# Transformer layer with indexed top-k attention, layer normalisation and a gated feed-forward

A Trainium2 kernel in raw Bass, and a series of changes to it. Each change is traced through the code, then its result is given.

The kernel runs one layer for 256 tokens, held as two blocks of 128: input projection, index scores with top-k selection, 16 heads of attention, output projection, a normalisation, a gated feed-forward of 22 tiles and a second normalisation. SP loads weights through the rings `raw_in` and `raw`; ACT copies each piece to a high part and DVE (or Pool, for four pieces) subtracts it to form a low part, so that PE forms each product with these weights from three float32r matmuls. PE accumulates in the four banks of `acc` and uses the four banks of `tp` for transposes, attention and the final shift. Residuals, statistics and normalisation run on DVE, table functions on ACT, and masks, constants and part of the softmax scaling on Pool. Every order between engines comes from explicit semaphores and counted waits.

## The inputs

The reference program's inputs, by name, type and shape:

~~~text
x: float32 [1, 256, 2048]
l0_w_in: float32 [2048, 848]
l0_q_norm: float32 [512]
l0_kv_norm: float32 [256]
l0_w_uq: float32 [512, 2048]
l0_w_qidx: float32 [512, 1024]
l0_w_uk: float32 [16, 128, 256]
l0_w_uv: float32 [16, 256, 128]
l0_w_out: float32 [2048, 2048]
l0_ln1_g: float32 [2048]
l0_ln1_b: float32 [2048]
l0_ffn_gate: float32 [2048, 5632]
l0_ffn_up: float32 [2048, 5632]
l0_ffn_down: float32 [5632, 2048]
l0_ln2_g: float32 [2048]
l0_ln2_b: float32 [2048]
l1_w_in: float32 [2048, 6160]
l1_w_gk_up: float32 [16, 1024]
l1_b_gk: float32 [1024]
l1_head_norm: float32 [512]
l1_w_out: float32 [2048, 2048]
l1_ln1_g: float32 [2048]
l1_ln1_b: float32 [2048]
l1_ffn_gate: float32 [2048, 5632]
l1_ffn_up: float32 [2048, 5632]
l1_ffn_down: float32 [5632, 2048]
l1_ln2_g: float32 [2048]
l1_ln2_b: float32 [2048]
~~~

## The kernel

This version passes the check below. Parts that the changes do not touch are left out, as marked.

~~~python
from contextlib import ExitStack
import numpy as np
import concourse.bass as bass
from concourse import mybir
F32 = mybir.dt.float32
F32R = mybir.dt.float32r
ACT = mybir.ActivationFunctionType
ALU = mybir.AluOpType
AX = mybir.AxisListType
P = 128
D = 2048
S = 256
TOK = S // P
KD = D // P
Q_RANK = 512
KV_RANK = 256
IDX_DIM = 64
IDX_HEADS = 16
HEADS = 16
HD = 128
TOPK = min(256, S // 4)
FFN = 5632
KF = FFN // P
ALPHA = 2.0 ** 0.25
EPS = 1e-5
ATTN_SCALE = HD ** -0.5
IDX_SCALE = (IDX_HEADS ** -0.5) * (IDX_DIM ** -0.5)
W_IN = Q_RANK + KV_RANK + IDX_DIM + IDX_HEADS
KQ = Q_RANK // P
KV = KV_RANK // P
GH = 4
GROUPS = HEADS // GH
KEYS = S + P
MASKED = 1e30
NOT_CAUSAL = -3.0e38
TAKEN = -3.4e38
NOT_TAKEN = -3.2e38
RAW_ELEMS = 2048
HALF = RAW_ELEMS // 2
RING = 4
IN_COLS = S + W_IN
IN_SLOTS = 7
IN_RING = 3
IN_HELD = 6
IN_CUT = S + Q_RANK
TWO_PARTS = 4
IN_SPLITS = KD + TWO_PARTS
WARM = 5
TURN_AT = 2
TURN_OUT = (4, 5, 6, 7)
R_QIDX = IN_SPLITS // 2
R_GROUP = 12
R_OUT = R_GROUP + 2 * GROUPS
R_FFN = R_OUT + KD
R_DOWN = R_FFN + 2 * KF
POOL_NORM = HEADS - GH
EARLY = 6
TILE_AFTER = (6, 10)
PIECE_OF = {s: s + EARLY for s in range(4 * GROUPS - EARLY)}
MORE = range(2 * R_GROUP + 4, 2 * R_GROUP + 8)
SPLIT_OF = {s: 2 * R_GROUP + 10 + s for s in range(10)}
SPLIT_OF.update({13: 2 * R_OUT + 4, 15: 2 * R_OUT + 5, 17: 2 * R_OUT + 6, 18: 2 * R_OUT + 7})
RELU = 3
CHUNKS = D // 512
LAST_PARTS = ((0, 0, 512), (1, 0, 512), (2, 0, 256), (2, 256, 512))
GC = 512
COL_GROUPS = D // GC
OUT_K = HALF // GC
OUT_HALVES = KD // OUT_K
DOWN_K = (2, 1) * 4 + (2, 2) * 8
DOWN_BLOCKS = len(DOWN_K) // 2
DOWN_K0 = tuple(sum(DOWN_K[:h]) for h in range(len(DOWN_K)))
HELD = len(DOWN_K) - 2 * RING
M_PIECE = (1, 1, 2, 2)
M_PER_GROUP = sum(M_PIECE)
M_GROUP = 4
M_OUT = M_GROUP + GROUPS * M_PER_GROUP
M_DOWN = M_OUT + COL_GROUPS
def first_bank(s):
    g, j = divmod(s, 4)
    return M_GROUP + M_PER_GROUP * g + sum(M_PIECE[:j])
FC = 2 * P
TILES = FFN // FC
TILE_HALVES = KD // 2
GU_EARLY = 5
T1_CHUNKS = (2, 3, 0, 1)
T1_HALVES = (4, 5, 6, 7, 0, 1, 2, 3)
USED_FFN = KD - 1 + (OUT_HALVES - 1) * COL_GROUPS
USED_DOWN = USED_FFN + 3 + (TILE_HALVES - 1) * (TILES - 1)
AFTER_IN = {R_QIDX: IN_SPLITS - 3, R_QIDX + 1: IN_SPLITS - 2, R_QIDX + 2: IN_SPLITS, R_QIDX + 3: IN_SPLITS}
def in_parts(k):
    if k < TWO_PARTS:
        return (2 * k, 0, IN_CUT), (2 * k + 1, IN_CUT, IN_COLS)
    return ((k + TWO_PARTS, 0, IN_COLS),)
def fills(r):
    return (r - R_QIDX) // RING + 1
def layer_kernel(nc, a):
    ctx = ExitStack()
    with ctx:
        def sb(name, shape, dt=F32):
            return ctx.enter_context(nc.sbuf_tensor(name, shape, dt))
        def sem(name):
            return ctx.enter_context(nc.semaphore(name))
# ... lines 104 to 107 left out
        act_t = sb("act_t", [P, KD, 2, S], F32R)
        base_r = nc.sbuf_base
        hid_t = sb("hid_t", [P, KF, 2, S], F32R)
        xn = sb("xn", [P, TOK, D])
        ident = sb("ident", [P, P])
        diag = sb("diag", [P, P])
        sig = sb("sig", [P, TOK, FC])
        hid = sb("hid", [P, TOK, FC])
        turned = sb("turned", [P, 2, S])
        stats = sb("stats", [P, TOK, COL_GROUPS * 6])
        small = sb("small", [P, 28])
        def at(base):
            offset = [base]
            def place(name, shape, dt=F32):
                t = nc.alloc_sbuf_tensor_at(name, shape, dt, offset=offset[0])
                offset[0] += int(np.prod(shape[1:])) * 4
                return t
            return place
        place = at(base_a)
# ... lines 127 to 159 left out
        PROJ = Q_RANK + KV_RANK + 2 * IDX_DIM + IDX_HEADS
        proj = place("proj", [P, TOK, PROJ])
        cq_t = place("cq_t", [P, KQ, 2, S], F32R)
        ckv_t = place("ckv_t", [P, KV, 2, S], F32R)
        kidx_t = place("kidx_t", [P, S])
        qidx_t = place("qidx_t", [P, IDX_HEADS * IDX_DIM // P, S])
        sq = place("sq", [P, Q_RANK])
        not_causal = place("not_causal", [P, KEYS])
        masked = place("masked", [P, P])
        rms_g = place("rms_g", [P, KQ + KV])
        ln1_rows = at(base_r + (KF * 2 * S - 2 * D) * 4)("ln1_rows", [P, 2, D])
        place = at(base_a)
        ln2_rows = place("ln2_rows", [P, 2, D])
        neg_ident = place("neg_ident", [P, P])
        ident_r = place("ident_r", [P, P], F32R)
        b_hi = place("b_hi", [P, (CHUNKS - 1) * 512], F32R)
        b_lo = place("b_lo", [P, (CHUNKS - 1) * 512], F32R)
        ssq = small[:, 0:4]
        rms_v = small[:, 4:8]
        rstd4 = small[:, 8:12]
        rms_r = small[:, 24:28]
        mean_var = small[:, 12:16]
        eps = small[:, 16:17]
        ln_s = small[:, 18:20]
        ln_r = small[:, 20:22]
        table_in = sb("table_in", [P, 2])
        row_min = sb("row_min", [P, 2, TOK])
        row_sum = sb("row_sum", [P, 2, TOK])
        row_inv = sb("row_inv", [P, 2, TOK])
        acc = ctx.enter_context(nc.psum_tensor("acc", [P, 4, 512], F32))
        tp = ctx.enter_context(nc.psum_tensor("tp", [P, 4, 512], F32))
        raw_full = [sem(f"raw_full{i}") for i in range(RING)]
        in_first = sem("in_first")
        in_full = [sem(f"in_full{i}") for i in range(IN_SLOTS)]
        warm_set = sem("warm_set")
        table_set = sem("table_set")
# ... lines 196 to 209 left out
        proj_q0_done = sem("proj_q0_done")
        proj_q1_done = sem("proj_q1_done")
        proj_t = sem("proj_t")
        c_hi = sem("c_hi")
        c_lo = sem("c_lo")
        in_q_full = sem("in_q_full")
        in_kv_full = sem("in_kv_full")
        acc_full = sem("acc_full")
        acc_t0_full = sem("acc_t0_full")
        taken = sem("taken")
        logits_full = sem("logits_full")
        relu_done = sem("relu_done")
        score_step = sem("score_step")
        mask_set = sem("mask_set")
        mask_done = sem("mask_done")
        top_step = sem("top_step")
        bias_raw = sem("bias_raw")
        bias_done = sem("bias_done")
        qk_full = sem("qk_full")
# ... lines 229 to 236 left out
        o_hi = sem("o_hi")
        o_lo = sem("o_lo")
        res_done = sem("res_done")
        stat_done = sem("stat_done")
        aggr_done = sem("aggr_done")
        eps_set = sem("eps_set")
        sqrt_done = sem("sqrt_done")
        diag_done = sem("diag_done")
        shift_full = sem("shift_full")
        ident_hi = sem("ident_hi")
        row_hi = sem("row_hi")
        row_lo = sem("row_lo")
        y_gained = sem("y_gained")
        rstd_done = sem("rstd_done")
        x1_scaled = sem("x1_scaled")
        x1_done = sem("x1_done")
        xt_full = sem("xt_full")
        xt_hi = sem("xt_hi")
        xt_lo = sem("xt_lo")
        out_begun = sem("out_begun")
        ffn_full = sem("ffn_full")
# ... lines 258 to 268 left out
        def flat(name):
            return a[name].rearrange("n p e -> (n p) e")
        w_out_rows, w_gu_rows, w_down_rows = flat("w_out"), flat("w_gu"), flat("w_down")
        def used_out(g, h):
            n = OUT_HALVES - 1
            return (pe_used, KD - 1 + n * g + h + 1) if h < n else (acc_full, M_OUT + g + 1)
        def used_ffn(i, h):
            n = TILE_HALVES - 1
            return (pe_used, USED_FFN + 3 + n * (i - 1) + h + 1) if h < n else (ffn_full, i + 1)
        def hid_of(i, x):
            tile = hid_flat[:, bass.ds(i * 4 * S, 4 * S)].rearrange("p (c x s) -> p c x s", c=2, x=2)
            return tile[:, :, x, :]
        def used_down(g, h):
            n = len(DOWN_K) - 1
            return (pe_used, USED_DOWN + n * g + h + 1) if h < n else (acc_full, M_DOWN + g + 1)
        def split_place(v):
            return (more_hi, more_lo) if v in MORE else (w_hi, w_lo)
        def before_split(v):
            if v < 2 * R_QIDX + RING or v in MORE:
                return None
            return used_static(v - RING if v - RING not in MORE else v - 2 * RING)
        values = (v_a[:, 0, :, :], v_a[:, 1, :, :], v_b)
        def used_static(v):
            if v < 2 * R_GROUP:
                return acc_full, v - 2 * R_QIDX + 1
            if v < 2 * R_OUT:
                return acc_full, first_bank(v - 2 * R_GROUP + 1)
            return used_out(*divmod(v - 2 * R_OUT, OUT_HALVES))
        @block.sync
        def _(sp):
            def load(r, slot, dst_elems, src):
                sp.wait_ge(lo_done, AFTER_IN.get(r, 2 * r - 6) if isinstance(r, int) else 2 * r - 6)
                sp.dma_start(raw[:, slot, 0:dst_elems], src).then_inc(raw_full[slot], 16)
            sp.dma_start(raw_in[:, 0, 0:IN_CUT], a["x_w"][0][:, 0:IN_CUT]).then_inc(in_first, 16)
            sp.dma_start(raw_in[:, 0, IN_CUT:IN_COLS], a["x_w"][0][:, IN_CUT:IN_COLS]).then_inc(in_full[0], 16)
            for k in range(1, KD):
                if k >= IN_SLOTS:
                    sp.wait_ge(lo_done, in_parts(k - IN_SLOTS)[-1][0] + 1)
                sp.dma_start(raw_in[:, k % IN_SLOTS, :], a["x_w"][k]).then_inc(in_full[k % IN_SLOTS], 16)
            def rows(dst, first, full):
                for n in range(2):
                    row = a["ln_rows"][first + n:first + n + 1, :].broadcast_to([P, D])
                    sp.dma_start(dst[:, n, :], row).then_inc(full, 16)
            for n in range(2):
                load(R_QIDX + n, (R_QIDX + n) % RING, RAW_ELEMS, a["w_qidx"][n])
            for g in range(GROUPS):
                r = R_GROUP + 2 * g
                load(r, r % RING, RAW_ELEMS, a["w_uq"][g])
                load(r + 1, (r + 1) % RING, RAW_ELEMS, a["w_ukv"][g])
                if g == 0:
                    sp.dma_start(xn[:], a["x"].rearrange("(t p) d -> p t d", p=P)).then_inc(xn_full, 16)
            with sp.Fori(0, COL_GROUPS) as g:
                for j in range(RING):
                    load(R_OUT + RING * g + j, j, RAW_ELEMS,
                         w_out_rows[bass.ds(g * P, P), j * RAW_ELEMS:(j + 1) * RAW_ELEMS])
            sp.wait_ge(pv_full, HEADS)
            rows(ln1_rows, 0, ln1_rows_full)
            with sp.Fori(0, TILES) as i:
                for j in range(RING):
                    load(R_FFN + RING * i + j, j, RAW_ELEMS,
                         w_gu_rows[bass.ds(i * P, P), j * RAW_ELEMS:(j + 1) * RAW_ELEMS])
            def load_down(g, b):
                k0, k1 = DOWN_K0[2 * b], DOWN_K0[2 * b] + DOWN_K[2 * b] + DOWN_K[2 * b + 1]
                load(R_DOWN + DOWN_BLOCKS * g + b, b % RING, (k1 - k0) * GC,
                     w_down_rows[bass.ds(g * P, P), k0 * GC:k1 * GC])
            for b in range(RING):
                load_down(0, b)
            sp.wait_ge(ffn_full, TILES)
            rows(ln2_rows, 2, ln2_rows_full)
            for b in range(RING, DOWN_BLOCKS):
                load_down(0, b)
            with sp.Fori(1, COL_GROUPS) as g:
                for b in range(DOWN_BLOCKS):
                    load_down(g, b)
            def store(n, t, c, c0=0, c1=512):
                sp.wait_ge(y_done, n)
                sp.dma_start(a["out"][t * P:(t + 1) * P, c * 512 + c0:c * 512 + c1],
                             xn[:, t, c * 512 + c0:c * 512 + c1]).then_inc(out_done, 16)
            for c in range(CHUNKS):
                store(c + 1, 0, c)
            store(CHUNKS + 1, 1, CHUNKS - 1)
            for n, (c, c0, c1) in enumerate(LAST_PARTS):
                store(CHUNKS + 2 + n, 1, c, c0, c1)
            sp.wait_ge(out_done, 16 * (CHUNKS + 1 + len(LAST_PARTS)))
        @block.scalar
        def _(act):
            def load_table(func):
                act.activation(table_in[:, 1:2], table_in[:, 0:1], func)
# ... lines 357 to 380 left out
            def take(m, dst):
                act.wait_ge(acc_full, m + 1)
                src = acc[:, m % 4, :]
                if len(dst.shape) == 3:
                    src = src.rearrange("p (n s) -> p n s", s=S)
                act.activation(dst, src, ACT.Copy).then_inc(taken, 1)
            def take_qidx(m):
                take(m, qidx_t[:, 2 * m:2 * m + 2, :])
# ... lines 389 to 403 left out
            def square(n, src, width):
                if n > 0:
                    act.wait_ge(ssq_done, n)
                act.activation(sq[:, 0:width], src, ACT.Square,
                               accum_out=ssq[:, n:n + 1]).then_inc(ssq_done, 1)
# ... lines 409 to 428 left out
            def c_hi_step(n):
                act.wait_ge(proj_t, n + 1)
                dst = cq_t[:, n, 0, :] if n < KQ else ckv_t[:, n - KQ, 0, :]
                act.activation(dst, tp[:, n % 4, (n // 4) * S:(n // 4 + 1) * S], ACT.Copy,
                               scale=rms_g[:, n:n + 1]).then_inc(c_hi, 1)
# ... lines 434 to 471 left out
            for s in range(HEADS + 4):
                if s >= 4:
                    act.wait_ge(pv_full, s - 3)
                    act.activation(o_t[:, s - 4, 0, :], tp[:, 3, 0:S], ACT.Copy).then_inc(o_hi, 1)
                if 3 <= s < HEADS + 3:
                    act.wait_ge(pt_full, s - 2)
                    act.activation(prob_t[:, (s - 3) % 2, :], tp[:, 2, 0:KEYS], ACT.Copy).then_inc(pt_done, 1)
                if s < HEADS:
                    for t in range(TOK):
# ... lines 481 to 487 left out
                if s in SPLIT_OF:
                    hi_static(SPLIT_OF[s])
            def hi_loop(used, raw_count, half, slot, n=HALF, first=None):
                first = half * n if first is None else first
                if half == 0:
                    act.wait_ge(raw_full[slot], 16 * raw_count)
                act.wait_ge(*used)
                act.activation(w_hi[:, (2 * slot + half) % RING, 0:n], raw[:, slot, first:first + n],
                               ACT.Copy).then_inc(hi_done, 1)
            def out_half(h, g):
                hi_loop(used_out(g, h - 4) if h >= 4 else used_out(g - 1, h + 4), fills(R_OUT + h // 2) + g,
                        h % 2, h // 2)
            with act.Fori(1, COL_GROUPS - 1) as g:
                for h in range(OUT_HALVES):
                    out_half(h, g)
            def hi_static_to(dst, used, r, half):
                if half == 0:
                    act.wait_ge(raw_full[r % RING], 16 * fills(r))
                if used is not None:
                    act.wait_ge(*used)
                act.activation(dst, raw[:, r % RING, half * HALF:(half + 1) * HALF], ACT.Copy).then_inc(hi_done, 1)
            for h in range(OUT_HALVES):
                r = R_OUT + RING * (COL_GROUPS - 1) + h // 2
                if h < RING:
                    hi_static_to(out_hi[:, h, :], None, r, h % 2)
                else:
                    hi_static_to(w_hi[:, h - RING, :], used_out(COL_GROUPS - 2, h), r, h % 2)
            for j in range(GU_EARLY):
                hi_static_to(gu_hi[:, j, :], None, R_FFN + j // 2, j % 2)
            def sqrt_step(t, n):
                act.wait_ge(aggr_done, n)
                act.activation(ln_s[:, t:t + 1], mean_var[:, 2 * t + 1:2 * t + 2], ACT.Sqrt,
                               bias=eps).then_inc(sqrt_done, 1)
            def turned_hi(t, n):
                c = T1_CHUNKS[n] if t == 1 else n
                act.wait_ge(xt_full, CHUNKS * t + n + 1)
                src = tp[:, c, :].rearrange("p (k s) -> p k s", s=P)
                act.activation(act_t[:, 4 * c:4 * c + 4, 0, t * P:(t + 1) * P], src, ACT.Copy).then_inc(xt_hi, 1)
            def late_hi(h):
                hi_static_to(w_hi[:, h % RING, :], used_out(COL_GROUPS - 1, h), R_FFN + h // 2, h % 2)
            act.wait_ge(eps_set, 1)
            load_table(ACT.Sqrt)
            sqrt_step(0, 1)
            turned_hi(0, 0)
            turned_hi(0, 1)
            turned_hi(0, 2)
            late_hi(5)
            turned_hi(0, 3)
            late_hi(6)
            late_hi(7)
# ... lines 538 to 540 left out
            def silu_step(i, c):
                act.wait_ge(ffn_full, i + 1)
                act.activation(sig[:], acc[:, 2 * c:2 * c + 2, 0:FC], ACT.Silu).then_inc(ffn_sig, 1)
            def hid_hi(i):
                act.wait_ge(ffn_turned, i + 1)
                act.activation(hid_of(i, 0), turned[:], ACT.Copy).then_inc(ffn_hi, 1)
            def ffn_tile(i, c):
                for h in range(TILE_HALVES):
# ... lines 549 to 555 left out
            with act.Fori(1, TILES // 2) as i:
                ffn_tile(2 * i, 0)
                ffn_tile(2 * i + 1, 1)
            def down_half(h, g):
                n = len(DOWN_K)
                used = used_down(g, h - 4) if h >= 4 else \
                    used_ffn(TILES - 1, h + 4) if isinstance(g, int) and g == 0 else used_down(g - 1, h + n - 4)
                hi_loop(used, fills(R_DOWN + h // 2) + DOWN_BLOCKS // RING * g, h % 2, h // 2 % RING,
                        n=DOWN_K[h] * GC, first=h % 2 * HALF)
            for h in range(len(DOWN_K)):
                down_half(h, 0)
                if h == 3:
                    silu_step(TILES - 1, 1)
                if h == 6:
                    hid_hi(TILES - 1)
            with act.Fori(1, COL_GROUPS - 1) as g:
                for h in range(len(DOWN_K)):
                    down_half(h, g)
            act.wait_ge(ln2_rows_full, 32)
            act.activation(ident_r[:], ident[:], ACT.Copy).then_inc(ident_hi, 1)
            act.activation(b_hi[:], ln2_rows[:, 1, 0:(CHUNKS - 1) * 512], ACT.Copy).then_inc(row_hi, 1)
            for h in range(HELD + RING):
                down_half(h, COL_GROUPS - 1)
            for h in range(HELD + RING, len(DOWN_K)):
                if h % 2 == 0:
                    act.wait_ge(raw_full[h // 2 % RING],
                                16 * fills(R_DOWN + DOWN_BLOCKS * (COL_GROUPS - 1) + h // 2))
                act.activation(down_hi[:, h - HELD - RING, 0:DOWN_K[h] * GC],
                               raw[:, h // 2 % RING, h % 2 * HALF:h % 2 * HALF + DOWN_K[h] * GC],
                               ACT.Copy).then_inc(hi_done, 1)
            load_table(ACT.Sqrt)
            sqrt_step(0, 3)
            sqrt_step(1, 4)
        @block.vector
        def _(dve):
            dve.memset(sig[:], 0.0).then_inc(warm_set, 1)
            def lo_in(k):
                for v, c0, c1 in in_parts(k):
# ... lines 594 to 596 left out
                    else:
                        n = k - KD + IN_HELD
                        hi_, lo_ = held_hi[:, n, c0:c1], held_lo[:, n, c0:c1]
                    dve.tensor_tensor(lo_, raw_in[:, k % IN_SLOTS, c0:c1], hi_, ALU.subtract).then_inc(lo_done, 1)
            def lo_static(v):
                r, half = divmod(v, 2)
                dve.wait_ge(hi_done, v + 1)
                dve.tensor_tensor(w_lo[:, v % RING, :], raw[:, r % RING, half * HALF:(half + 1) * HALF],
                                  w_hi[:, v % RING, :], ALU.subtract).then_inc(lo_done, 1)
            for k in range(KD):
                lo_in(k)
            for half in range(2):
                lo_static(2 * R_QIDX + half)
            def rms_chain(n, width):
                cols = slice(TOK * n, TOK * n + TOK)
                mean, root, inv = rstd4[:, cols], rms_v[:, cols], rms_r[:, cols]
                dve.wait_ge(ssq_done, TOK * n + TOK)
                dve.tensor_scalar(mean, ssq[:, cols], 1.0 / width, EPS, ALU.mult, ALU.add).then_inc(rms_var, 1)
                dve.wait_ge(rms_sqrt, n + 1)
                dve.reciprocal(inv, root).then_inc(rms_inv, 1)
                dve.wait_ge(rms_inv, 4 * n + 1)
                dve.tensor_tensor(root, inv, inv, ALU.mult).then_inc(rms_inv, 1)
                dve.wait_ge(rms_inv, 4 * n + 2)
                dve.scalar_tensor_tensor(out=root, in0=root, scalar=-0.5, in1=mean, op0=ALU.mult,
                                         op1=ALU.mult).then_inc(rms_inv, 1)
                dve.wait_ge(rms_inv, 4 * n + 3)
                dve.scalar_tensor_tensor(out=mean, in0=root, scalar=1.5, in1=inv, op0=ALU.add,
                                         op1=ALU.mult).then_inc(rms_inv, 1)
                dve.wait_ge(rms_inv, 4 * n + 4)
            def c_lo_step(n):
# ... lines 627 to 629 left out
                dve.scalar_tensor_tensor(out=lo_, in0=tp[:, n % 4, (n // 4) * S:(n // 4 + 1) * S],
                                         scalar=rms_g[:, n:n + 1], in1=hi_, op0=ALU.mult,
                                         op1=ALU.subtract).then_inc(c_lo, 1)
            rms_chain(0, Q_RANK)
            dve.tensor_scalar(proj[:, 1, 0:Q_RANK], acc[:, 2, :], rstd4[:, 1:2], None,
# ... lines 635 to 677 left out
            for s in range(HEADS + 4):
# ... lines 679 to 706 left out
                if POOL_NORM < s <= HEADS:
                    dve.wait_ge(inv_done, s)
                    dve.wait_ge(prob_done, 2 * (s - 1))
                    for t, cols in blocks:
                        dve.tensor_scalar(prob[:, (s - 1) % 3, cols], prob[:, (s - 1) % 3, cols],
                                          row_inv[:, s % 2, t:t + 1], None, ALU.mult).then_inc(prob_done, 1)
            def lo_loop(v, half, slot, n=HALF, first=None):
                first = half * n if first is None else first
                dve.wait_ge(hi_done, v + 1)
                h = (2 * slot + half) % RING
                dve.tensor_tensor(w_lo[:, h, 0:n], raw[:, slot, first:first + n], w_hi[:, h, 0:n],
                                  ALU.subtract).then_inc(lo_done, 1)
            def residual(g, t, m0, n0):
                part = xn[:, t, g * GC:(g + 1) * GC]
                if t == 0:
                    dve.wait_ge(acc_t0_full, m0 - M_OUT + g + 1)
                else:
                    dve.wait_ge(acc_full, m0 + g + 1)
                dve.scalar_tensor_tensor(out=part, in0=part, scalar=ALPHA, in1=acc[:, 2 * (g % 2) + t, :],
                                         op0=ALU.mult, op1=ALU.add).then_inc(res_done, 1)
                dve.wait_ge(res_done, n0 + TOK * g + t + 1)
                dve.bn_stats(stats[:, t, 6 * g:6 * g + 6], part).then_inc(stat_done, 1)
            def lo_to(dst, src_hi, v, slot, half, n=HALF):
                dve.wait_ge(hi_done, v + 1)
                dve.tensor_tensor(dst, raw[:, slot, half * HALF:half * HALF + n], src_hi,
                                  ALU.subtract).then_inc(lo_done, 1)
            dve.wait_ge(xn_full, 16)
            for g in range(COL_GROUPS):
# ... lines 735 to 741 left out
                        residual(g - 1, h // 2 - 2, M_OUT, 0)
                    elif 0 < g < COL_GROUPS - 1 and h in (2, 4):
                        residual(g - 1, h // 2 - 1, M_OUT, 0)
            dve.wait_ge(out_begun, 1)
            dve.scalar_tensor_tensor(out=acc[:, 3, :], in0=xn[:, 1, 3 * GC:4 * GC], scalar=ALPHA, in1=acc[:, 3, :],
                                     op0=ALU.mult, op1=ALU.add).then_inc(res_done, 1)
            for j in range(GU_EARLY):
                lo_to(gu_lo[:, j, :], gu_hi[:, j, :], 2 * R_FFN + j, j // 2, j % 2)
            def row_var(t, n):
                dve.wait_ge(stat_done, TOK * COL_GROUPS * ((n + 1) // 2) - 1 + t)
                dve.bn_aggr(mean_var[:, 2 * t:2 * t + 2], stats[:, t, :]).then_inc(aggr_done, 1)
            def row_rstd(t, n):
                dve.wait_ge(sqrt_done, n)
                dve.reciprocal(ln_r[:, t:t + 1], ln_s[:, t:t + 1]).then_inc(rstd_done, 1)
                dve.wait_ge(rstd_done, n)
            def row_stats(t, n):
                row_var(t, n)
                row_rstd(t, n)
            def centre(t, c, rows_, scaled):
                part = xn[:, t, c * 512:(c + 1) * 512]
                src = acc[:, 3, :] if (t, c) == (1, 3) else part
                dve.scalar_tensor_tensor(out=part, in0=src, scalar=mean_var[:, 2 * t:2 * t + 1],
                                         in1=rows_[:, 0, c * 512:(c + 1) * 512], op0=ALU.subtract,
                                         op1=ALU.mult).then_inc(scaled, 1)
            def shift(t, c, rows_, scaled, done, n=None):
                part = xn[:, t, c * 512:(c + 1) * 512]
                dve.wait_ge(scaled, CHUNKS * t + (c if n is None else n) + 1)
                dve.scalar_tensor_tensor(out=part, in0=part, scalar=ln_r[:, t:t + 1],
                                         in1=rows_[:, 1, c * 512:(c + 1) * 512], op0=ALU.mult,
                                         op1=ALU.add).then_inc(done, 1)
            def normalize(t, rows_, scaled, done):
                for c in range(CHUNKS):
                    centre(t, c, rows_, scaled)
                    if c > 0:
                        shift(t, c - 1, rows_, scaled, done)
                shift(t, CHUNKS - 1, rows_, scaled, done)
            def turned_lo(t, n):
                c = T1_CHUNKS[n] if t == 1 else n
                dve.wait_ge(xt_hi, CHUNKS * t + n + 1)
                dve.tensor_tensor(act_t[:, 4 * c:4 * c + 4, 1, t * P:(t + 1) * P],
                                  tp[:, c, :].rearrange("p (k s) -> p k s", s=P),
                                  act_t[:, 4 * c:4 * c + 4, 0, t * P:(t + 1) * P], ALU.subtract).then_inc(xt_lo, 1)
            def late_lo(h):
                lo_loop(2 * R_FFN + h, h % 2, h // 2)
            def last_residual(n_acc, n_res):
                part = xn[:, 0, 3 * GC:4 * GC]
                dve.wait_ge(acc_t0_full, n_acc)
                dve.scalar_tensor_tensor(out=part, in0=part, scalar=ALPHA, in1=acc[:, 2, :], op0=ALU.mult,
                                         op1=ALU.add).then_inc(res_done, 1)
                dve.wait_ge(res_done, n_res)
                dve.bn_stats(stats[:, 0, 18:24], part).then_inc(stat_done, 1)
            last_residual(COL_GROUPS, TOK * COL_GROUPS)
            row_stats(0, 1)
# ... lines 795 to 798 left out
            dve.wait_ge(acc_full, M_OUT + COL_GROUPS)
            dve.bn_stats(stats[:, 1, 18:24], acc[:, 3, :]).then_inc(stat_done, 1)
            def centre_1(n):
                centre(1, T1_CHUNKS[n], ln1_rows, x1_scaled)
            def shift_1(n):
                shift(1, T1_CHUNKS[n], ln1_rows, x1_scaled, x1_done, n)
# ... lines 805 to 821 left out
            def gate_up(i, c):
                dve.wait_ge(ffn_sig, i + 1)
                dve.tensor_tensor(hid[:], sig[:], acc[:, 2 * c:2 * c + 2, FC:2 * FC], ALU.mult).then_inc(ffn_hid, 1)
            def turn_hid(i, to):
                if to[0] == 0:
# ... lines 827 to 834 left out
            def hid_lo(i):
                dve.wait_ge(ffn_hi, i + 1)
                dve.tensor_tensor(hid_of(i, 1), turned[:], hid_of(i, 0), ALU.subtract).then_inc(ffn_lo, 1)
            def ffn_tile(i, c):
                for h in range(TILE_HALVES):
# ... lines 840 to 851 left out
            for g in range(COL_GROUPS):
                for h in range(len(DOWN_K)):
# ... lines 854 to 859 left out
                    if g == 0 and h == 3:
                        gate_up(TILES - 1, 1)
                        turn_hid(TILES - 1, (0, 1))
                    if g == 0 and h == 4:
                        turn_hid(TILES - 1, (2, 3))
                    if g == 0 and h == 6:
                        hid_lo(TILES - 1)
                    if g > 0 and h in (2, 4):
                        residual(g - 1, h // 2 - 1, M_DOWN, TOK * COL_GROUPS)
                    if (g, h) == (COL_GROUPS - 1, 6):
                        dve.wait_ge(row_hi, 1)
                        dve.tensor_tensor(b_lo[:], ln2_rows[:, 1, 0:(CHUNKS - 1) * 512], b_hi[:],
                                          ALU.subtract).then_inc(row_lo, 1)
            dve.wait_ge(*used_down(COL_GROUPS - 1, HELD - 1))
            dve.scalar_tensor_tensor(out=acc[:, 3, :], in0=xn[:, 1, 3 * GC:4 * GC], scalar=ALPHA, in1=acc[:, 3, :],
                                     op0=ALU.mult, op1=ALU.add).then_inc(res_done, 1)
            dve.wait_ge(ln2_rows_full, 32)
            for c in range(CHUNKS - 1):
                part = xn[:, 1, c * 512:(c + 1) * 512]
                dve.tensor_tensor(part, part, ln2_rows[:, 0, c * 512:(c + 1) * 512], ALU.mult).then_inc(y_gained, 1)
            last_residual(M_DOWN - M_OUT + COL_GROUPS, 2 * TOK * COL_GROUPS)
            row_stats(0, 3)
            normalize(0, ln2_rows, y_scaled, y_done)
            dve.wait_ge(acc_full, M_DOWN + COL_GROUPS)
            dve.bn_stats(stats[:, 1, 18:24], acc[:, 3, :]).then_inc(stat_done, 1)
            row_stats(1, 4)
            dve.wait_ge(ident_done, 4)
            dve.tensor_scalar(diag[:], neg_ident[:], mean_var[:, 2:3], ln_r[:, 1:2], ALU.mult,
                              ALU.mult).then_inc(diag_done, 1)
            part = xn[:, 1, 3 * GC:4 * GC]
            dve.scalar_tensor_tensor(out=part, in0=acc[:, 3, :], scalar=mean_var[:, 2:3],
                                     in1=ln2_rows[:, 0, 3 * GC:4 * GC], op0=ALU.subtract,
                                     op1=ALU.mult).then_inc(y_scaled, 1)
            dve.wait_ge(y_scaled, CHUNKS + 1)
            dve.scalar_tensor_tensor(out=part, in0=part, scalar=ln_r[:, 1:2], in1=ln2_rows[:, 1, 3 * GC:4 * GC],
                                     op0=ALU.mult, op1=ALU.add).then_inc(y_done, 1)
            for c, c0, c1 in LAST_PARTS:
                part = xn[:, 1, c * 512 + c0:c * 512 + c1]
                dve.wait_ge(shift_full, c + 1)
                dve.scalar_tensor_tensor(out=part, in0=part, scalar=ln_r[:, 1:2], in1=tp[:, c, c0:c1], op0=ALU.mult,
                                         op1=ALU.add).then_inc(y_done, 1)
        @block.gpsimd
        def _(pool):
            pool.memset(table_in[:], 1.0).then_inc(table_set, 1)
            pool.memset(eps, EPS).then_inc(eps_set, 1)
            pool.memset(ident[:], 0.0).then_inc(ident_done, 1)
            pool.wait_ge(ident_done, 1)
            pool.affine_select(out=ident[:], in_=ident[:], compare_op=ALU.not_equal, fill=1.0, base=0,
                               pattern=[[-1, P]], channel_multiplier=1).then_inc(ident_done, 1)
            pool.wait_ge(hi_done, IN_SPLITS - IN_HELD)
            pool.dma_start(rms_g[:], a["rms_g_t"]).then_inc(rms_full, 16)
            blocks = ((0, slice(0, P), P), (1, slice(P, KEYS), S))
            pool.memset(not_causal[:], 0.0).then_inc(mask_set, 1)
            pool.memset(masked[:], 0.0).then_inc(mask_set, 1)
            pool.wait_ge(mask_set, 2)
            for t, cols, n in blocks:
                half_set = pool.affine_select(out=not_causal[:, cols], in_=not_causal[:, cols],
                                              compare_op=ALU.is_ge, fill=NOT_CAUSAL, base=t * P,
                                              pattern=[[-1, n]], channel_multiplier=1)
            half_set.then_inc(mask_done, 1)
            pool.affine_select(out=masked[:], in_=masked[:], compare_op=ALU.is_ge, fill=MASKED, base=0,
                               pattern=[[-1, P]], channel_multiplier=1).then_inc(mask_done, 1)
            def lo_pool(v):
                pool.wait_ge(hi_done, v + 1)
                pool.wait_ge(lo_done, v)
                w = v % RING
                pool.tensor_tensor(more_lo[:, w, :], raw[:, v // 2 % RING, v % 2 * HALF:(v % 2 + 1) * HALF],
                                   more_hi[:, w, :], ALU.subtract).then_inc(lo_done, 1)
            pool.wait_ge(score_step, 2 * IDX_HEADS)
            for v in MORE:
                lo_pool(v)
            for s in range(POOL_NORM):
                pool.wait_ge(inv_done, s + 1)
                for t, cols, n in blocks:
                    pool.tensor_scalar(prob[:, s % 3, cols], prob[:, s % 3, cols],
                                       row_inv[:, (s + 1) % 2, t:t + 1], None, ALU.mult).then_inc(prob_done, 1)
            pool.wait_ge(ffn_full, TILES)
            pool.memset(neg_ident[:], 0.0).then_inc(ident_done, 1)
            pool.wait_ge(ident_done, 3)
            pool.affine_select(out=neg_ident[:], in_=neg_ident[:], compare_op=ALU.not_equal, fill=-1.0, base=0,
                               pattern=[[-1, P]], channel_multiplier=1).then_inc(ident_done, 1)
        @block.tensor
        def _(pe):
            pe.wait_ge(warm_set, 1)
            for _ in range(WARM):
                pe.matmul(tp[:, 0, 0:S], sig[:, 0, 0:P], sig[:, 1, :], start=True, stop=True)
            def in_product(k, t, b):
                c0, c1 = ((S, IN_CUT), (IN_CUT, IN_COLS))[b]
                tok = slice(t * P, (t + 1) * P)
                if k < KD - IN_HELD:
# ... lines 950 to 956 left out
            def in_wait(k, part):
                parts = in_parts(k)
                if part < len(parts):
                    pe.wait_ge(lo_done, parts[part][0] + 1)
# ... lines 961 to 978 left out
            def turn(t, tiles):
                for n in tiles:
                    last = pe.transpose(tp[:, n % 4, (n // 4) * S + t * P:(n // 4) * S + (t + 1) * P],
                                        proj[:, t, n * P:(n + 1) * P], ident[:])
                    if t == TOK - 1:
                        last.then_inc(proj_t, 1)
# ... lines 985 to 987 left out
            for k in range(first_held, KD):
                if k == first_held + TURN_AT:
                    pe.wait_ge(ident_done, 2)
                    pe.wait_ge(proj_q0_done, 1)
                    pe.wait_ge(proj_q1_done, 1)
# ... lines 993 to 1060 left out
            def product(bank0, t, lhs, k, parts, w, n, start, stop, resumed=False):
                for x, part in ((0, parts[0]), (0, parts[1]), (1, parts[0])):
                    last = pe.matmul(acc[:, bank0 + t, :], lhs[:, k, x, t * P:(t + 1) * P],
                                     part[:, w, n * GC:(n + 1) * GC],
                                     start=(start and x == 0 and part is parts[0]), stop=(stop and x == 1),
                                     skip_group_check=resumed)
                return last
            def wide(bank0, lhs, w, k_n, stop):
                def of(t, k, n):
                    return product(bank0, t, lhs, k, (w_hi, w_lo), w, n, k == 0, stop and (k, n) == k_n[-1])
# ... lines 1071 to 1183 left out
            def first_tile():
# ... lines 1185 to 1199 left out
                for n, h in enumerate(T1_HALVES):
                    if n % 2 == 0:
                        pe.wait_ge(xt_lo, CHUNKS + n // 2 + 1)
                    last = gu_half(1, 1, h, first=T1_HALVES[0], last=T1_HALVES[-1])
                    if n < 3:
                        last.then_inc(pe_used, 1)
                    if n in (1, 3):
                        turn_in(1, 2 + n // 2)
                last.then_inc(ffn_full, 1)
            def ffn_tile(i, c):
                if not (isinstance(i, int) and i == 1):
                    pe.wait_ge(ffn_hid, i - 1)
                for h in range(TILE_HALVES):
                    pe.wait_ge(lo_done, 2 * R_FFN + TILE_HALVES * i + h + 1)
                    for n in range(2):
                        for t in range(TOK):
                            last = product(2 * c, t, act_t, 2 * h + n, (w_hi, w_lo), h % RING, n,
                                           (h, n) == (0, 0), (h, n) == (TILE_HALVES - 1, 1))
                    last.then_inc(*((pe_used, 1) if h < TILE_HALVES - 1 else (ffn_full, 1)))
            first_tile()
            ffn_tile(1, 1)
            with pe.Fori(1, TILES // 2) as i:
                ffn_tile(2 * i, 0)
                ffn_tile(2 * i + 1, 1)
            def down_half(g, h, tokens):
                parts = (down_hi, down_lo) if g == COL_GROUPS - 1 and h >= HELD + RING else (w_hi, w_lo)
                for n in range(DOWN_K[h]):
                    k = DOWN_K0[h] + n
                    for t in tokens:
                        paused = g == COL_GROUPS - 1 and t == 1 and h == HELD - 1 and n == DOWN_K[h] - 1
                        last = product(2 * (g % 2), t, hid_t, k, parts, h % RING, n, k == 0,
                                       k == KF - 1 or paused, g == COL_GROUPS - 1 and t == 1 and h >= HELD)
                return last
            def down_group(g):
                both = range(TOK)
                pe.wait_ge(res_done, TOK * (COL_GROUPS - 1 + g))
                pe.wait_ge(ffn_hid, TILES - 1 + g % 2)
                held = HELD if g == COL_GROUPS - 1 else len(DOWN_K) - 1
                for h in range(held):
                    pe.wait_ge(lo_done, 2 * R_DOWN + len(DOWN_K) * g + h + 1)
                    if g == 0 and h == 0:
                        pe.wait_ge(ffn_lo, TILES - 1)
                    down_half(g, h, both).then_inc(pe_used, 1)
                for t in both:
                    if g == COL_GROUPS - 1 and t == 1:
                        pe.wait_ge(res_done, 2 * TOK * COL_GROUPS - 1)
                    for h in range(held, len(DOWN_K)):
                        if t == 0:
                            pe.wait_ge(lo_done, 2 * R_DOWN + len(DOWN_K) * g + h + 1)
                        if g == 0:
                            pe.wait_ge(ffn_lo, TILES)
                        last = down_half(g, h, (t,))
                    last.then_inc(*((acc_t0_full, 1) if t == 0 else (acc_full, 1)))
            for g in range(COL_GROUPS):
                down_group(g)
            pe.wait_ge(ident_hi, 1)
            pe.wait_ge(row_lo, 1)
            for c in range(CHUNKS - 1):
                for part in (b_hi, b_lo):
                    pe.matmul(tp[:, c, :], ident_r[:], part[:, c * 512:(c + 1) * 512], start=(part is b_hi), stop=False)
            pe.wait_ge(diag_done, 1)
            for c in range(CHUNKS - 1):
                pe.matmul(tp[:, c, :], diag[:], ln2_rows[:, 0, c * 512:(c + 1) * 512], start=False,
                          stop=True).then_inc(shift_full, 1)
_OUT = ((1, S, D), "float32")
def kernel(**inputs):
    from concourse import bacc
    from concourse.bass_utils import run_bass_kernel_spmd
    w = {n: np.asarray(v) for n, v in inputs.items()}
    def k_tiles(m, cols):
        k, n = m.shape
        return m.reshape(k // P, P, n // cols, cols).transpose(2, 1, 0, 3).reshape(n // cols, P, -1)
# ... lines 1272 to 1290 left out
    for name, value in arrays.items():
        value = np.ascontiguousarray(value)
        feed["in_" + name] = value
        aps[name] = nc.dram_tensor("in_" + name, value.shape, mybir.dt.from_np(value.dtype),
                                   kind="ExternalInput").ap()
    aps["out"] = nc.dram_tensor("out_0", (S, D), F32, kind="ExternalOutput").ap()
# ... lines 1297 to 1300 left out
~~~

## The check

Each version is built for the chip and then run in the instruction-level simulator with its race detector on. The run must end, and the outputs must be finite and agree with the reference within bounds. A version can fail by a data race (a PSUM bank conflict among them), a semaphore race, a deadlock, NaN or inf, wrong values, a read of memory that it has not written, or a refusal by the build. The simulator fills memory that was never written with NaN and refuses most reads of bytes that still belong to an earlier tile.

## Change 1, to the kernel above

~~~diff
--- before.py
+++ after.py
@@ -525,7 +525,6 @@
                 act.activation(act_t[:, 4 * c:4 * c + 4, 0, t * P:(t + 1) * P], src, ACT.Copy).then_inc(xt_hi, 1)
             def late_hi(h):
                 hi_static_to(w_hi[:, h % RING, :], used_out(COL_GROUPS - 1, h), R_FFN + h // 2, h % 2)
-            act.wait_ge(eps_set, 1)
             load_table(ACT.Sqrt)
             sqrt_step(0, 1)
             turned_hi(0, 0)
~~~

The change deletes the scalar engine's wait on `eps_set` ahead of `load_table(ACT.Sqrt)` and `sqrt_step(0, 1)`, leaving the Pool memset of `eps` and its increment in place. Two things are to be checked: whether the remaining waits order that memset before `sqrt_step` reads `eps` as its bias, and whether `load_table(ACT.Sqrt)` needs nothing that `eps_set` guarded.

Pool writes `eps` in its second instruction, `pool.memset(eps, EPS)`. The reader, ACT's `sqrt_step(0, 1)`, stands behind `act.wait_ge(aggr_done, n)` with n = 1. DVE raises `aggr_done` in `bn_aggr`, after its head loop, and at `s` = 13 that loop passes `dve.wait_ge(prob_done, 2 * (s - 1))`, a wait for 24. Pool's loop supplies those 24, two for each of `POOL_NORM` = 12 heads; DVE's own increments follow the wait. The Trainium skill's GPSIMD Engine Reference has each Q7 core finish its share of an instruction before starting the next, and completion takes all eight cores. The 24th increment therefore finds `eps` written, and the order Pool, DVE, ACT is closed.

`load_table` reads `table_in[:, 0:1]` and writes `table_in[:, 1:2]`; it never touches `eps`. Pool fills `table_in` in its first instruction. Ahead of `load_table`, ACT waits on `used_out(COL_GROUPS - 2, h)`, at h = 7 `acc_full` at 31, which PE raises in the output projection, after its `pe.wait_ge(ident_done, 2)` in the input projection. Pool signals that count after both memsets, so the table input is ready as well.

Verdict: it passes the check.

Result: the version passed the check.

## Change 2, to the kernel above

~~~diff
--- before.py
+++ after.py
@@ -168,21 +168,16 @@
         masked = place("masked", [P, P])
         rms_g = place("rms_g", [P, KQ + KV])
         ln1_rows = at(base_r + (KF * 2 * S - 2 * D) * 4)("ln1_rows", [P, 2, D])
-        place = at(base_a)
-        ln2_rows = place("ln2_rows", [P, 2, D])
-        neg_ident = place("neg_ident", [P, P])
-        ident_r = place("ident_r", [P, P], F32R)
-        b_hi = place("b_hi", [P, (CHUNKS - 1) * 512], F32R)
-        b_lo = place("b_lo", [P, (CHUNKS - 1) * 512], F32R)
+        ln2_rows = at(base_a)("ln2_rows", [P, 2, D])
         ssq = small[:, 0:4]
         rms_v = small[:, 4:8]
         rstd4 = small[:, 8:12]
         rms_r = small[:, 24:28]
         mean_var = small[:, 12:16]
-        eps = small[:, 16:17]
         ln_s = small[:, 18:20]
         ln_r = small[:, 20:22]
         table_in = sb("table_in", [P, 2])
+        eps = sb("eps", [P, 1])
         row_min = sb("row_min", [P, 2, TOK])
         row_sum = sb("row_sum", [P, 2, TOK])
         row_inv = sb("row_inv", [P, 2, TOK])
@@ -216,6 +211,7 @@
         in_kv_full = sem("in_kv_full")
         acc_full = sem("acc_full")
         acc_t0_full = sem("acc_t0_full")
+        half_full = sem("half_full")
         taken = sem("taken")
         logits_full = sem("logits_full")
         relu_done = sem("relu_done")
@@ -243,9 +239,6 @@
         sqrt_done = sem("sqrt_done")
         diag_done = sem("diag_done")
         shift_full = sem("shift_full")
-        ident_hi = sem("ident_hi")
-        row_hi = sem("row_hi")
-        row_lo = sem("row_lo")
         y_gained = sem("y_gained")
         rstd_done = sem("rstd_done")
         x1_scaled = sem("x1_scaled")
@@ -517,7 +510,7 @@
             def sqrt_step(t, n):
                 act.wait_ge(aggr_done, n)
                 act.activation(ln_s[:, t:t + 1], mean_var[:, 2 * t + 1:2 * t + 2], ACT.Sqrt,
-                               bias=eps).then_inc(sqrt_done, 1)
+                               bias=eps[:]).then_inc(sqrt_done, 1)
             def turned_hi(t, n):
                 c = T1_CHUNKS[n] if t == 1 else n
                 act.wait_ge(xt_full, CHUNKS * t + n + 1)
@@ -571,9 +564,6 @@
             with act.Fori(1, COL_GROUPS - 1) as g:
                 for h in range(len(DOWN_K)):
                     down_half(h, g)
-            act.wait_ge(ln2_rows_full, 32)
-            act.activation(ident_r[:], ident[:], ACT.Copy).then_inc(ident_hi, 1)
-            act.activation(b_hi[:], ln2_rows[:, 1, 0:(CHUNKS - 1) * 512], ACT.Copy).then_inc(row_hi, 1)
             for h in range(HELD + RING):
                 down_half(h, COL_GROUPS - 1)
             for h in range(HELD + RING, len(DOWN_K)):
@@ -866,10 +856,6 @@
                         hid_lo(TILES - 1)
                     if g > 0 and h in (2, 4):
                         residual(g - 1, h // 2 - 1, M_DOWN, TOK * COL_GROUPS)
-                    if (g, h) == (COL_GROUPS - 1, 6):
-                        dve.wait_ge(row_hi, 1)
-                        dve.tensor_tensor(b_lo[:], ln2_rows[:, 1, 0:(CHUNKS - 1) * 512], b_hi[:],
-                                          ALU.subtract).then_inc(row_lo, 1)
             dve.wait_ge(*used_down(COL_GROUPS - 1, HELD - 1))
             dve.scalar_tensor_tensor(out=acc[:, 3, :], in0=xn[:, 1, 3 * GC:4 * GC], scalar=ALPHA, in1=acc[:, 3, :],
                                      op0=ALU.mult, op1=ALU.add).then_inc(res_done, 1)
@@ -883,9 +869,10 @@
             dve.wait_ge(acc_full, M_DOWN + COL_GROUPS)
             dve.bn_stats(stats[:, 1, 18:24], acc[:, 3, :]).then_inc(stat_done, 1)
             row_stats(1, 4)
-            dve.wait_ge(ident_done, 4)
-            dve.tensor_scalar(diag[:], neg_ident[:], mean_var[:, 2:3], ln_r[:, 1:2], ALU.mult,
-                              ALU.mult).then_inc(diag_done, 1)
+            dve.scalar_tensor_tensor(out=ln_s[:, 0:1], in0=mean_var[:, 2:3], scalar=-1.0, in1=ln_r[:, 1:2],
+                                     op0=ALU.mult, op1=ALU.mult).then_inc(rstd_done, 1)
+            dve.wait_ge(rstd_done, 5)
+            dve.tensor_scalar(diag[:], ident[:], ln_s[:, 0:1], None, ALU.mult).then_inc(diag_done, 1)
             part = xn[:, 1, 3 * GC:4 * GC]
             dve.scalar_tensor_tensor(out=part, in0=acc[:, 3, :], scalar=mean_var[:, 2:3],
                                      in1=ln2_rows[:, 0, 3 * GC:4 * GC], op0=ALU.subtract,
@@ -901,7 +888,7 @@
         @block.gpsimd
         def _(pool):
             pool.memset(table_in[:], 1.0).then_inc(table_set, 1)
-            pool.memset(eps, EPS).then_inc(eps_set, 1)
+            pool.memset(eps[:], EPS).then_inc(eps_set, 1)
             pool.memset(ident[:], 0.0).then_inc(ident_done, 1)
             pool.wait_ge(ident_done, 1)
             pool.affine_select(out=ident[:], in_=ident[:], compare_op=ALU.not_equal, fill=1.0, base=0,
@@ -933,11 +920,6 @@
                 for t, cols, n in blocks:
                     pool.tensor_scalar(prob[:, s % 3, cols], prob[:, s % 3, cols],
                                        row_inv[:, (s + 1) % 2, t:t + 1], None, ALU.mult).then_inc(prob_done, 1)
-            pool.wait_ge(ffn_full, TILES)
-            pool.memset(neg_ident[:], 0.0).then_inc(ident_done, 1)
-            pool.wait_ge(ident_done, 3)
-            pool.affine_select(out=neg_ident[:], in_=neg_ident[:], compare_op=ALU.not_equal, fill=-1.0, base=0,
-                               pattern=[[-1, P]], channel_multiplier=1).then_inc(ident_done, 1)
         @block.tensor
         def _(pe):
             pe.wait_ge(warm_set, 1)
@@ -1252,11 +1234,9 @@
                     last.then_inc(*((acc_t0_full, 1) if t == 0 else (acc_full, 1)))
             for g in range(COL_GROUPS):
                 down_group(g)
-            pe.wait_ge(ident_hi, 1)
-            pe.wait_ge(row_lo, 1)
+            pe.wait_ge(ln2_rows_full, 32)
             for c in range(CHUNKS - 1):
-                for part in (b_hi, b_lo):
-                    pe.matmul(tp[:, c, :], ident_r[:], part[:, c * 512:(c + 1) * 512], start=(part is b_hi), stop=False)
+                pe.matmul(tp[:, c, :], ident[:], ln2_rows[:, 1, c * 512:(c + 1) * 512], start=True, stop=False)
             pe.wait_ge(diag_done, 1)
             for c in range(CHUNKS - 1):
                 pe.matmul(tp[:, c, :], diag[:], ln2_rows[:, 0, c * 512:(c + 1) * 512], start=False,
~~~

The change builds the final shift from `ident`, `ln2_rows` and a scaled `diag`, drops the split copies and `neg_ident`, gives `eps` its own tensor and declares `half_full`. Two things are to be checked: whether every earlier use of `tp` banks 0 to 2 is finished before the `ident` matmuls, and whether `ln_s[:, 0:1]` is free for reuse and ordered by `rstd_done` before `diag` reads it.

Between the attention stage and the `ident` matmuls, the printed readers of `tp` banks 0 to 2 are ACT's `turned_hi` and DVE's `turned_lo`. Each of the eight `turned_lo` calls waits on `xt_hi`, reads its bank and raises `xt_lo`. PE's `first_tile` waits `pe.wait_ge(xt_lo, CHUNKS + n // 2 + 1)`, which is 8 at n = 6. Group 0 of the down projection adds `pe.wait_ge(ffn_lo, TILES)`, 22 increments from DVE behind ACT's `ffn_hi`. The Trainium skill's PSUM page makes both queues strict FIFO, so their older reads are finished when the `ident` matmuls follow. `ln2_rows_full` at 32 is two whole DMAs, and PE waited for `ident_done` at 2 long before. DVE, which now scales `ident` into `diag`, passed its wait for `prob_done` at 24 in the head loop, a count that Pool reaches only after writing `ident`.

ACT's `sqrt_step(0, 3)` last wrote `ln_s[:, 0:1]`. DVE's reciprocal in `row_stats(0, 3)` read it and was waited for at `rstd_done` 3; `sqrt_step(1, 4)` writes column 1 only. `row_stats(1, 4)` ends at `rstd_done` 4, with `mean_var` and `ln_r` complete. The new product raises 5, and `dve.wait_ge(rstd_done, 5)` precedes `diag`, which holds minus mean times reciprocal deviation, the value it held before.

Verdict: it passes the check.

Result: the version passed the check.

## Change 3, on top of change 2

~~~diff
--- before.py
+++ after.py
@@ -211,7 +211,6 @@
         in_kv_full = sem("in_kv_full")
         acc_full = sem("acc_full")
         acc_t0_full = sem("acc_t0_full")
-        half_full = sem("half_full")
         taken = sem("taken")
         logits_full = sem("logits_full")
         relu_done = sem("relu_done")
@@ -518,7 +517,6 @@
                 act.activation(act_t[:, 4 * c:4 * c + 4, 0, t * P:(t + 1) * P], src, ACT.Copy).then_inc(xt_hi, 1)
             def late_hi(h):
                 hi_static_to(w_hi[:, h % RING, :], used_out(COL_GROUPS - 1, h), R_FFN + h // 2, h % 2)
-            act.wait_ge(eps_set, 1)
             load_table(ACT.Sqrt)
             sqrt_step(0, 1)
             turned_hi(0, 0)
~~~

The change removes the unused semaphore `half_full` and the scalar engine's wait on `eps_set` before `load_table(ACT.Sqrt)`. Two things are to be checked: whether some other chain of semaphores orders the Pool memset of the separate tensor `eps` before `sqrt_step(0, 1)` reads it, and whether no instruction still increments or waits on `half_full`.

`eps` is a tensor of one column, written once, by `pool.memset(eps[:], EPS)`, Pool's second instruction. Much later in the same stream Pool scales `prob`, two `prob_done` increments for each of 12 heads. Each Q7 core takes Pool's instructions in order, and an instruction completes only when all eight cores have, so a count of 24 includes the memset. DVE waits for 24 at `s` = 13 in `dve.wait_ge(prob_done, 2 * (s - 1))`, then goes on to `row_stats(0, 1)`, whose `bn_aggr` raises `aggr_done` to 1. `sqrt_step(0, 1)` opens with a wait for that 1, so its `bias=eps[:]` reads written memory. `load_table(ACT.Sqrt)` touches only `table_in`, filled one instruction before `eps`; ACT has by then waited for `acc_full` at 31, past PE's `pe.wait_ge(ident_done, 2)`.

In the version it starts from, `half_full` stands only in its declaration. The increments of `down_group` go to `pe_used`, `acc_t0_full` and `acc_full`, and the last `bn_stats` is gated by `acc_full` at `M_DOWN + COL_GROUPS` = 36. No wait loses its source and no increment loses its target.

Verdict: it passes the check.

Result: the version passed the check.

## Change 4, on top of change 2

~~~diff
--- before.py
+++ after.py
@@ -114,7 +114,7 @@
         sig = sb("sig", [P, TOK, FC])
         hid = sb("hid", [P, TOK, FC])
         turned = sb("turned", [P, 2, S])
-        stats = sb("stats", [P, TOK, COL_GROUPS * 6])
+        stats = sb("stats", [P, TOK, (COL_GROUPS + 1) * 6])
         small = sb("small", [P, 28])
         def at(base):
             offset = [base]
@@ -738,8 +738,8 @@
             for j in range(GU_EARLY):
                 lo_to(gu_lo[:, j, :], gu_hi[:, j, :], 2 * R_FFN + j, j // 2, j % 2)
             def row_var(t, n):
-                dve.wait_ge(stat_done, TOK * COL_GROUPS * ((n + 1) // 2) - 1 + t)
-                dve.bn_aggr(mean_var[:, 2 * t:2 * t + 2], stats[:, t, :]).then_inc(aggr_done, 1)
+                dve.wait_ge(stat_done, TOK * COL_GROUPS * ((n + 1) // 2) - 1 + t + n // 4)
+                dve.bn_aggr(mean_var[:, 2 * t:2 * t + 2], stats[:, t, 0:6 * (COL_GROUPS + n // 4)]).then_inc(aggr_done, 1)
             def row_rstd(t, n):
                 dve.wait_ge(sqrt_done, n)
                 dve.reciprocal(ln_r[:, t:t + 1], ln_s[:, t:t + 1]).then_inc(rstd_done, 1)
@@ -866,8 +866,10 @@
             last_residual(M_DOWN - M_OUT + COL_GROUPS, 2 * TOK * COL_GROUPS)
             row_stats(0, 3)
             normalize(0, ln2_rows, y_scaled, y_done)
+            dve.wait_ge(half_full, 1)
+            dve.bn_stats(stats[:, 1, 18:24], acc[:, 3, 0:S]).then_inc(stat_done, 1)
             dve.wait_ge(acc_full, M_DOWN + COL_GROUPS)
-            dve.bn_stats(stats[:, 1, 18:24], acc[:, 3, :]).then_inc(stat_done, 1)
+            dve.bn_stats(stats[:, 1, 24:30], acc[:, 3, S:2 * S]).then_inc(stat_done, 1)
             row_stats(1, 4)
             dve.scalar_tensor_tensor(out=ln_s[:, 0:1], in0=mean_var[:, 2:3], scalar=-1.0, in1=ln_r[:, 1:2],
                                      op0=ALU.mult, op1=ALU.mult).then_inc(rstd_done, 1)
@@ -1212,6 +1214,18 @@
                         last = product(2 * (g % 2), t, hid_t, k, parts, h % RING, n, k == 0,
                                        k == KF - 1 or paused, g == COL_GROUPS - 1 and t == 1 and h >= HELD)
                 return last
+            def down_end(h):
+                for half in range(2):
+                    cols = slice(half * S, half * S + S)
+                    for n in range(DOWN_K[h]):
+                        k = DOWN_K0[h] + n
+                        for x, part in ((0, down_hi), (0, down_lo), (1, down_hi)):
+                            last = pe.matmul(acc[:, 3, cols], hid_t[:, k, x, P:2 * P],
+                                             part[:, h % RING, n * GC + half * S:n * GC + half * S + S],
+                                             start=False, stop=(k == KF - 1 and x == 1), skip_group_check=True)
+                    if half == 0:
+                        last.then_inc(half_full, 1)
+                return last
             def down_group(g):
                 both = range(TOK)
                 pe.wait_ge(res_done, TOK * (COL_GROUPS - 1 + g))
@@ -1230,7 +1244,10 @@
                             pe.wait_ge(lo_done, 2 * R_DOWN + len(DOWN_K) * g + h + 1)
                         if g == 0:
                             pe.wait_ge(ffn_lo, TILES)
-                        last = down_half(g, h, (t,))
+                        if (g, t, h) == (COL_GROUPS - 1, 1, len(DOWN_K) - 1):
+                            last = down_end(h)
+                        else:
+                            last = down_half(g, h, (t,))
                     last.then_inc(*((acc_t0_full, 1) if t == 0 else (acc_full, 1)))
             for g in range(COL_GROUPS):
                 down_group(g)
~~~

The change splits the last down-projection step into two column halves, signals the first through `half_full`, and takes separate `bn_stats` of each half into an enlarged `stats`. Two things are to be checked: whether the read of `acc[:, 3, 0:S]` is kept apart from matmuls still writing that bank, and whether `bn_aggr` waits for and correctly weights the five unequal groups.

`acc` is `[P, 4, 512]` in fp32, so `acc[:, 3, :]` is 2048 bytes per partition, one whole PSUM bank. `down_end` runs at h = 23, where `DOWN_K[h]` is 2, so each half issues 2 × 3 = 6 matmuls into that bank on all 128 partitions. The sixth raises `half_full`. PE then goes straight on with six more into `acc[:, 3, 256:512]`, and only the last of those raises `acc_full`.

DVE's `dve.bn_stats(stats[:, 1, 18:24], acc[:, 3, 0:S])` waits for `half_full` at 1; its wait on `acc_full` comes after it. The columns are disjoint, but the Trainium skill's PSUM page forbids two engines in one bank and quadrant at once, reads and disjoint columns included, and a colliding read returns wrong data. Nothing orders this read against the second six writes.

`row_var(1, 4)` waits for 16 - 1 + 1 + 1 = 17: 8 from the first normalisation, 7 from the second's residuals and 2 halves. That count closes. The weighting decides nothing, since one of its five groups comes from the unordered read, which is a data race.

Verdict: it fails with a data race.

Result: the version failed with a data race.

~~~text
PsumBankConflict: PSUM bank conflict (core 0): DVE READ(acc) and the earlier PE WRITE(acc) both use PSUM bank 3, partitions 0-31, and nothing orders them: the earlier instruction is PE instruction #4393 and engine DVE is only synchronized with PE instructions through #4387. Two engines may not access one 2048-byte PSUM bank within the same 32-partition quadrant at the same time, reads included and whether or not their bytes overlap (here partitions 0-127 on PE and 0-127 on DVE): the bank is one single-ported RAM per partition and the hardware does not arbitrate. On trn2 the NEFF runs to completion and NRT reports TRAINIUM_NC_ERROR_TYPE_PSUM_COLLISION (NRT_EXEC_COMPLETED_WITH_ERR, code 1004), a colliding read can return corrupted data and a colliding Activation or DVE write is mostly dropped; measured for every pairing of a PE write, an Activation read or write and a DVE read or write in one block, clean across quadrants and across banks. Order the two with a semaphore wait, or put them on different banks. (neuron-cc's scheduler fences such pairs, in a pass concourse does not run; Tile serializes the accesses to each PSUM bank.)
[cut]
~~~
